# A change to a kernel

A Trainium2 kernel in raw Bass. Each change is traced through the code before it is run; then its result is given, and at the end why.

## The inputs

From the reference program:

~~~python
D_MODEL = 1024
BATCH = 1
SEQ = 2048
DEPTH = 2
DEC_BATCH = 8
DEC_SEQ = 4
PAST_LEN = 4096
PAGE_SIZE = 128
N_MIXERS = 2
N_A = (DEPTH + 1) // 2
N_B = DEPTH // 2
D_PLE = 256
EPS = 1e-6
D_RNN = D_MODEL
N_LRU_BLOCKS = 8
LRU_BLOCK = D_RNN // N_LRU_BLOCKS
CONV_W = 4
LRU_C = 8.0
HEAD_DIM = 64
N_HEADS = D_MODEL // HEAD_DIM
N_KV = N_HEADS // 4
GROUP = N_HEADS // N_KV
Q_W = N_HEADS * HEAD_DIM
KV_W = N_KV * HEAD_DIM
D_ATT = Q_W
WINDOW = 128
BLOCK = 128
ALIBI_MAX = 8.0
NEG_INF = -1e30
kernel_name = 'hybrid_rglru_swa_sink_decoder_step'
_drawn_inputs = setup_inputs
def setup_inputs(seed: int = 0) -> dict:
    key = jax.random.key(seed)
    ks = jax.random.split(key, 26)
    def nrm(k, shape, scale):
        return jax.random.normal(k, shape, jnp.float32) * scale
    a0 = jax.random.uniform(ks[20], (N_A, D_RNN), jnp.float32, 0.9, 0.999)
    s0 = a0 ** (1.0 / LRU_C)
    return {
        'x_prompt': nrm(ks[0], (BATCH, SEQ, D_MODEL), 1.0),
        'x_sample': nrm(ks[1], (DEC_BATCH, DEC_SEQ, D_MODEL), 1.0),
        'p_prompt': nrm(ks[2], (DEPTH, BATCH, SEQ, D_PLE), 1.0),
        'p_sample': nrm(ks[3], (DEPTH, DEC_BATCH, DEC_SEQ, D_PLE), 1.0),
        'state_lru_h': nrm(ks[4], (N_A, DEC_BATCH, D_RNN), 0.5),
        'state_conv': nrm(ks[5], (N_A, DEC_BATCH, CONV_W - 1, D_RNN), 1.0),
        'cache_k': nrm(ks[6], (N_B, DEC_BATCH, WINDOW, N_KV, HEAD_DIM), 1.0),
        'cache_v': nrm(ks[7], (N_B, DEC_BATCH, WINDOW, N_KV, HEAD_DIM), 1.0),
        'norm_g': 1.0 + nrm(ks[8], (DEPTH, D_MODEL), 0.02),
        'final_norm_g': 1.0 + nrm(ks[9], (D_MODEL,), 0.02),
        'ple_norm_g': 1.0 + nrm(ks[10], (DEPTH, D_MODEL), 0.02),
        'w_ple_gate': nrm(ks[11], (DEPTH, D_MODEL, D_MODEL), D_MODEL ** -0.5),
        'w_ple_proj': nrm(ks[12], (DEPTH, D_PLE, D_MODEL), D_PLE ** -0.5),
        'w_in_a': nrm(ks[13], (N_A, D_MODEL, 2 * D_RNN), D_MODEL ** -0.5),
        'conv_w_a': nrm(ks[14], (N_A, CONV_W, D_RNN), CONV_W ** -0.5),
        'conv_b_a': nrm(ks[15], (N_A, D_RNN), 0.01),
        'w_rgate': nrm(ks[16], (N_A, N_LRU_BLOCKS, LRU_BLOCK, LRU_BLOCK), LRU_BLOCK ** -0.5),
        'b_rgate': nrm(ks[17], (N_A, D_RNN), 0.01),
        'w_igate': nrm(ks[18], (N_A, N_LRU_BLOCKS, LRU_BLOCK, LRU_BLOCK), LRU_BLOCK ** -0.5),
        'b_igate': nrm(ks[19], (N_A, D_RNN), 0.01),
        'lru_lambda': jnp.log(s0) - jnp.log1p(-s0),
        'w_out_a': nrm(ks[21], (N_A, D_RNN, D_MODEL), D_RNN ** -0.5),
        'w_in_b': nrm(ks[22], (N_B, D_MODEL, Q_W + 2 * KV_W + D_ATT), D_MODEL ** -0.5),
        'sinks': nrm(ks[23], (N_B, N_HEADS), 0.5),
        'w_out_b': nrm(ks[24], (N_B, D_ATT, D_MODEL), D_ATT ** -0.5),
    }
def setup_inputs(seed=0):
    import zlib
    import numpy as np
    out = dict(_drawn_inputs(seed))
    spreads = {}
    factors = {'final_norm_g': 8.11, 'ple_norm_g': 29.313, 'b_rgate': 8.0, 'b_igate': 8.0, 'sinks': 7.054}
    for name, (base, spread) in spreads.items():
        noise = np.random.default_rng([zlib.crc32(name.encode()), seed]).standard_normal(out[name].shape)
        drawn = base * np.exp(spread * noise) if base else spread * noise
        out[name] = jnp.asarray(drawn.astype(out[name].dtype))
    for name, factor in factors.items():
        out[name] = (out[name] * factor).astype(out[name].dtype)
    return out
~~~

## The kernel

This version passes the check below. Parts that the changes do not touch are left out, as marked.

~~~python
from contextlib import ExitStack
import concourse.bass as bass
from concourse import mybir
F32 = mybir.dt.float32
F32R = mybir.dt.float32r
ALU = mybir.AluOpType
ACT = mybir.ActivationFunctionType
AX_X = mybir.AxisListType.X
D = 1024
KT = D // 128
SEQ = 2048
GROUPS = 4
TP = SEQ // GROUPS
NSEQ, ST = 8, 4
SG = NSEQ // GROUPS
TS = SG * ST
T = TP + TS
C = T // 2
TB = C - TS
TAPS = 4
PREV = TAPS - 1
SEG = PREV + ST
PAD = 2
FLAT = TP + PAD + SG * SEG
XBW = FLAT + PREV
S0 = TP + PAD
NH, HD, NKV = 16, 64, 4
WIN = 128
BLK = 128
NB = TP // BLK
NU = NB * NKV
SW = WIN + ST
EPS = 1e-6
MASKED = 1e33
ORDER = [("X", 0), ("X", 1), ("X", 2)]
# ... lines 36 to 51 left out
Z1 = len(ORDER)
for _m in range(KT):
    ORDER += [("z", _m), ("p", _m)]
NBLK = len(ORDER)
AT = {b: c for c, b in enumerate(ORDER)}
RING, STAGE = 4, 2
AHEAD = RING - 1
assert NBLK % RING == 0 and NBLK % STAGE == 0
FILL = (KT - 2) * KT // NU
WHOLE = {max(0, -(-KT * (j - 1) // FILL) - 1): j for j in range(1, KT)}
RI_BEFORE = {2: 0, 3: 1}
RI_BEFORE.update({2 * n: n for n in range(2, KT)})
PAIR = []
_turn = 0
for _b in ORDER:
    if _b[0] in "Pp" or _b == ("v", 0):
# ... lines 68 to 71 left out
def before_in_pair(c):
    return next(p for p in range(c - 1, c - NBLK - 1, -1) if PAIR[p % NBLK] == PAIR[c])
FREE_HEAD = 4
def is_small(c):
    return ORDER[c % NBLK][0] in "Pp"
def slope(head):
    return 2.0 ** (-8.0 * (head + 1) / NH)
V_G0, V_G1, V_P0, V_P1, V_FIN = 0, 8, 16, 24, 32
V_CW, V_CB, V_BR, V_BI, V_LAM, V_SINK, V_SINKS = 40, 72, 80, 88, 96, 104, 120
NVEC = 124
N_IN0, N_FIN, N_PL0, N_IN1, N_PL1 = range(5)
NORMS = 5
DVE_CHAIN, ACT_CHAIN = 130, 8
class Stage:
    def __init__(self, nc, ctx, name, per, head=0, step=1):
        self.sem = ctx.enter_context(nc.semaphore(name))
        self.per, self.head, self.step = per, head, step
    def at(self, g, n):
        if isinstance(g, tuple):
            g, n = g[0], n + g[1] * self.per
        assert (isinstance(g, int) and g) or self.head + n > 0
        return g * (self.per * self.step) + (self.head + n) * self.step
def build(nc, A):
    ctx = ExitStack()
    with ctx:
        base = 16512
        place = [base]
        def sb_at(name, shape, dt, offset):
            return nc.alloc_sbuf_tensor_at(name, [128] + list(shape), dt, offset=offset)
        def sb(name, shape, dt=F32):
            n = 4
            for s in shape:
                n *= s
            off = place[0]
            place[0] += (n + 31) // 32 * 32
            return sb_at(name, shape, dt, off)
        H = sb("resid", [KT, T])
        a_at = place[0]
        Ahi = sb("a_hi", [KT, T], F32R)
        Alo = sb("a_lo", [KT, T], F32R)
        Bhi = sb("b_hi", [KT, T], F32R)
        Blo = sb("b_lo", [KT, T], F32R)
        Q = sb_at("q", [KT, T], F32, a_at)
        LR = sb("lru_or_o", [4, FLAT])
# ... lines 116 to 118 left out
        KS = sb_at("ks", [2, SG, SW], F32, p_at)
        KSX = sb_at("ks_swapped", [2, SG, SW], F32, p_at + 4 * 2 * SG * SW)
        VS = sb_at("vs", [SG, NKV * HD], F32, p_at + 8 * 2 * SG * SW)
        VN = sb_at("vs_new", [SG, NKV * HD], F32, p_at + 8 * 2 * SG * SW + 4 * SG * NKV * HD)
        assert 8 * 2 * SG * SW + 8 * SG * NKV * HD <= 16 * T
        WH = sb("w_hi", [RING, KT, 128], F32R)
        WL = sb("w_lo", [RING, KT, 128], F32R)
        WS = sb("w_stage", [STAGE, KT, 128])
        WRI = sb("w_ri", [2 * KT, 128])
        K = sb("k", [2, BLK + TP])
        KX = sb("k_swapped", [2, BLK + TP])
        V = sb("v", [1 + NB, NKV * HD])
        t_at = place[0]
        XB = sb("conv_in", [2, XBW])
        XC = sb("conv_out", [2, FLAT])
        TR = sb("gate_r", [FLAT])
        AA = sb("decay", [FLAT])
        TH = sb("decay_th", [FLAT])
        TI = sb("gate_i", [FLAT])
        SC = sb_at("scores", [3, 4, 2 * BLK], F32, t_at)
        PT = sb_at("probs_t", [2, 4 * BLK], F32, t_at + 12288)
        VT = sb_at("v_t", [2, T], F32, t_at)
        PS_ = sb_at("p_stage", [2, T], F32, t_at)
        XS = sb_at("x_stage", [2, T], F32, t_at + 8 * T)
        assert 16384 <= place[0] - t_at and 16 * T <= place[0] - t_at
        GH = sb("gate_half", [2, T])
        TG = sb("gate_tanh", [3, T])
        R = sb("inv_rms", [T])
        RN = sb("inv_rms_in0", [T])
        SQ = sb("square", [2, T])
        ACC = sb("square_sum", [T])
        ACCN = sb("square_sum_in0", [T])
        DIST = sb("dist", [2 * BLK])
        DIST0 = sb("dist_first", [2 * BLK])
        TBS = sb("bias_s", [2, SG * SW])
        IDN = sb("identity", [128])
        ONE = sb("ones", [128])
        VEC = sb("vec", [NVEC])
        C1 = sb("lru_c", [2, KT])
        EPT = sb("eps", [1])
        QS = sb("qs", [SG, NKV, 32])
        OS = sb("os", [KT, TS])
        HC = sb("h_carry", [KT])
        HST = sb("h_state", [KT, SG])
        HSO = sb("h_state_out", [KT, SG])
        CC = sb("conv_carry", [KT, PREV])
        CST = sb("conv_state", [KT, SG, PREV])
        CSO = sb("conv_state_out", [KT, SG, PREV])
        MX = sb("row_max", [4, 4])
        NM = sb("row_max_neg", [4, 4])
        ES = sb("sink_exp", [4, 4])
        DEN = sb("row_sum", [4, 4])
        SP = sb("softplus_tmp", [6, KT])
        assert place[0] <= nc.sbuf_usable_end, place[0]
        PSUM = ctx.enter_context(nc.psum_tensor("psum", [128, 8, 512], F32))
        def pair(p):
            return PSUM[:, 2 * p:2 * p + 2, 0:C]
        def halves(ap):
            return ap.rearrange("p (a c) -> p a c", a=2)
        def samples(ap):
            return ap.rearrange("p (s t) -> p s t", t=ST)
        def segments(ap):
            return ap.rearrange("p (s w) -> p s w", w=SEG)
        def square_of(o, k):
            return LR[:, k % 2, 0:T] if o == "in0" else SQ[:, k % 2, :]
        def stage(name, per, head=0, step=1):
            return Stage(nc, ctx, name, per, head, step)
        consts_in = stage("consts_in", 0, step=16)
# ... lines 187 to 192 left out
        proj_done = stage("proj_done", NBLK, head=1)
        proj_free = stage("proj_free", NBLK, head=FREE_HEAD)
        x_in = [stage(f"x_in{i}", KT // 2, step=16) for i in range(2)]
        h_in = stage("h_in", 1, head=1, step=16)
        state_in = stage("state_in", 2, step=16)
        state_out = stage("state_out", 2, step=16)
        p_in = stage("p_in", 2, step=16)
# ... lines 200 to 202 left out
        y_out = stage("y_out", 1, step=16)
        end_out = stage("end_out", 0, step=16)
        ops = ("in0", "y0", "pl0", "in1", "y1", "pl1")
        hi = {o: stage(o + "_hi", KT) for o in ops}
        lo = {o: stage(o + "_lo", KT) for o in ops}
# ... lines 208 to 214 left out
        y_fin = stage("y_fin", KT)
# ... lines 216 to 243 left out
        def _(sp):
            def load_weights(g, j):
                if not (isinstance(g, int) and j < STAGE):
                    sp.wait_ge(w_lo.sem, w_lo.at(g, j - STAGE + 1))
                c, s = j % NBLK, j % STAGE
                if is_small(c):
                    n = KT * (ORDER[c][0] == "p") + ORDER[c][1]
                    sp.dma_start(WS[:, s, 0:2, :], A["w_small"][n]).then_inc(w_in[s].sem, 16)
                else:
                    n = sum(not is_small(x) for x in range(c))
                    sp.dma_start(WS[:, s, :, :], A["w_big"][n]).then_inc(w_in[s].sem, 16)
            def group_of(ap, g):
                if isinstance(g, int):
                    return ap[g]
                v = ap[bass.ds(g, 1)]
                if len(ap.shape) == 3:
                    return v.rearrange("a p x -> (a p) x")
                if len(ap.shape) == 4:
                    return v.rearrange("a p x y -> (a p) x y")
                return v.rearrange("a p x y z -> (a p) x y z")
            def load_x(g, k, group):
                if k >= 2 or not isinstance(g, int):
                    sp.wait_ge(lo["in0"].sem, lo["in0"].at(g, k - 1))
                sp.dma_start(XS[:, k % 2, :], group_of(A["x"], group)[:, k, :]).then_inc(x_in[k % 2].sem, 16)
            load_x(0, 0, 0)
            load_x(0, 1, 0)
            for dst, src in ((VEC[:], A["vec"]), (DIST[:], A["dist"][0]), (DIST0[:], A["dist"][1]),
                             (TBS[:], A["bias_s"]), (IDN[:], A["ident"]), (WRI[:], A["w_ri"])):
                sp.dma_start(dst, src).then_inc(consts_in.sem, 16)
            for j in range(STAGE):
                load_weights(0, j)
            sp.dma_start(H[:], A["x"][0]).then_inc(h_in.sem, 16)
            for k in range(2, KT):
                load_x(0, k, 0)
            for j in range(STAGE, AHEAD):
                load_weights(0, j)
            with sp.Fori(0, GROUPS) as g:
                for c in range(NBLK):
                    load_weights(g, c + AHEAD)
                    if c == 0:
                        sp.dma_start(CST[:], group_of(A["conv_state"], g)).then_inc(state_in.sem, 16)
                        sp.dma_start(HST[:], group_of(A["h_state"], g)).then_inc(state_in.sem, 16)
                    if c == 11:
                        sp.wait_ge(y_fin.sem, y_fin.at(g, KT))
                        sp.dma_start(group_of(A["y_out"], g), H[:]).then_inc(y_out.sem, 16)
                    if c == 14:
                        sp.wait_ge(y_out.sem, y_out.at(g, 1))
                        sp.dma_start(H[:], group_of(A["x"], g)).then_inc(h_in.sem, 16)
                    if c == O0 + 4:
                        sp.wait_ge(proj_done.sem, proj_done.at(g, O0 + 1))
                        sp.dma_start(PS_[:], group_of(A["p0"], g)).then_inc(p_in.sem, 16)
                        sp.dma_start(group_of(A["h_state_out"], g), HSO[:]).then_inc(state_out.sem, 16)
                        sp.dma_start(group_of(A["conv_state_out"], g), CSO[:]).then_inc(state_out.sem, 16)
                    if c == L1 + 3:
                        sp.wait_ge(proj_done.sem, proj_done.at(g, L1))
                        sp.dma_start(KS[:, :, :, 0:WIN], group_of(A["k_cache"], g)).then_inc(ks_in.sem, 16)
                        sp.dma_start(KSX[:, :, :, 0:WIN], group_of(A["k_cache_x"], g)).then_inc(ks_in.sem, 16)
                        sp.dma_start(VS[:], group_of(A["v_cache"], g)).then_inc(ks_in.sem, 16)
                    if c == Q1 + 1:
                        sp.wait_ge(proj_free.sem, proj_free.at(g, AT["k", 1] + 1))
                        for a in (0, 64):
                            b = 64 - a
# ... lines 306 to 315 left out
                    if c == O1 + 4:
                        sp.wait_ge(proj_done.sem, proj_done.at(g, O1 + 1))
                        sp.dma_start(PS_[:], group_of(A["p1"], g)).then_inc(p_in.sem, 16)
                    if c == O1 + 5:
                        load_x((g, 1), 0, g + 1)
                        load_x((g, 1), 1, g + 1)
                    if c > Z1 and (c - Z1) % 2 and (c - Z1) // 2 + 2 < KT:
                        load_x((g, 1), (c - Z1) // 2 + 2, g + 1)
            sp.wait_ge(y_fin.sem, y_fin.at(GROUPS, KT))
            sp.dma_start(A["y_out"][GROUPS], H[:]).then_inc(end_out.sem, 16)
            sp.wait_ge(carry_done.sem, carry_done.at(GROUPS, 0))
            sp.dma_start(A["h_out"], HC[:]).then_inc(end_out.sem, 16)
            sp.dma_start(A["conv_out"], CC[:]).then_inc(end_out.sem, 16)
            sp.dma_start(A["k_out"], K[:, :, 0:BLK]).then_inc(end_out.sem, 16)
            sp.dma_start(A["v_out"], V[:, 0, :]).then_inc(end_out.sem, 16)
            sp.wait_ge(end_out.sem, 5 * 16)
            sp.wait_ge(y_out.sem, y_out.at(GROUPS, 0))
            sp.wait_ge(state_out.sem, state_out.at(GROUPS, 0))
            sp.wait_ge(kv_out.sem, kv_out.at(GROUPS, 0))
            for j in range(AHEAD):
                sp.wait_ge(w_in[j % STAGE].sem, w_in[j % STAGE].at(GROUPS, j // STAGE + 1))
        @block.gpsimd
        def _(pool):
            def split_low(g, j):
                n = 2 if is_small(j) else KT
                pool.wait_ge(w_hi.sem, w_hi.at(g, j + 1))
                nc.gpsimd.tensor_tensor(WL[:, j % RING, 0:n, :], WS[:, j % STAGE, 0:n, :],
                                        WH[:, j % RING, 0:n, :].bitcast(F32), ALU.subtract).then_inc(w_lo.sem, 1)
            def add_square(g, o, k):
                acc = ACCN if o == "in0" else ACC
                pool.wait_ge(squared[o].sem, squared[o].at(g, k + 1))
                if k >= 2:
                    pool.wait_ge(added[o].sem, added[o].at(g, k - 1))
                nc.gpsimd.tensor_tensor(acc[:], acc[:], square_of(o, k), ALU.add).then_inc(added[o].sem, 1)
            def y_value(g, o, i, t):
                pool.wait_ge(silu_done.sem, silu_done.at(g, i + 1))
                tg = TG[:, t % 3]
                if o == "y0":
                    nc.gpsimd.tensor_tensor(tg[:, 0:TP], tg[:, 0:TP], LR[:, t % 4, 0:TP], ALU.mult)
                    ins = nc.gpsimd.tensor_tensor(samples(tg[:, TP:T]), samples(tg[:, TP:T]),
                                                  segments(LR[:, t % 4, S0:])[:, :, PREV:], ALU.mult)
                else:
                    pool.wait_ge(o_read.sem, o_read.at(g, 4 * (t // 2) + NB))
                    nc.gpsimd.tensor_tensor(tg[:, 0:TP], tg[:, 0:TP], LR[:, t % 4, 0:TP], ALU.mult)
                    ins = nc.gpsimd.tensor_tensor(tg[:, TP:T], tg[:, TP:T], OS[:, t, :], ALU.mult)
                ins.then_inc(y_val[o].sem, 1)
            def y_low(g, o, t, dst_lo, dst_hi):
                pool.wait_ge(hi[o].sem, hi[o].at(g, t + 1))
                nc.gpsimd.tensor_tensor(dst_lo[:, t, :], TG[:, t % 3, :], dst_hi[:, t, :].bitcast(F32),
                                        ALU.subtract).then_inc(lo[o].sem, 1)
            nc.gpsimd.memset(ONE[:], 1.0).then_inc(memset_done.sem, 1)
            for t in (HC, CC, K, KX, V, QS):
                nc.gpsimd.memset(t[:], 0.0).then_inc(memset_done.sem, 1)
            nc.gpsimd.memset(ACC[:], 0.0).then_inc(added["fin"].sem, 1)
            nc.gpsimd.memset(EPT[:], EPS).then_inc(memset_done.sem, 1)
            for j in range(STAGE):
                split_low(0, j)
            for k in range(1, KT):
                add_square(0, "in0", k)
            for j in range(STAGE, AHEAD):
                split_low(0, j)
            with pool.Fori(0, GROUPS) as g:
                for c in range(NBLK):
# ... lines 379 to 390 left out
                            for t in (2 * kv, 2 * kv + 1):
                                y_low(g, "y1", t, Alo, Ahi)
                        continue
                    sum_first = m and kind in "Oo" or kind in "Pp"
                    if not kind or not sum_first:
                        split_low(g, c + AHEAD)
                    if m and kind in "Oo":
                        add_square(g, "pl0" if kind == "O" else "pl1", m)
                    if kind == "P" and m > 1:
                        add_square(g, "in1", m - 1)
                    if kind == "P" and m == KT - 1:
                        add_square(g, "in1", m)
                    if kind == "p":
                        if m > 1:
                            add_square(g, "fin", m - 1)
                        if m < KT - 1:
                            add_square((g, 1), "in0", m + 1)
                    if kind and sum_first:
                        split_low(g, c + AHEAD)
                add_square(g, "fin", KT - 2)
                add_square(g, "fin", KT - 1)
        @block.scalar
        def _(act):
            chain = [0]
            def link(g, ins):
                chain[0] += 1
                ins.then_inc(act_chain.sem, 1)
                act.wait_ge(act_chain.sem, act_chain.at(g, chain[0]))
            def split_high(g, j):
                act.wait_ge(w_in[j % STAGE].sem, w_in[j % STAGE].at(g, j // STAGE + 1))
                if not (isinstance(g, int) and j < RING):
                    act.wait_ge(proj_done.sem, proj_done.at(g, j - RING + 1))
                n = 2 if is_small(j) else KT
                nc.scalar.activation(WH[:, j % RING, 0:n, :], WS[:, j % STAGE, 0:n, :], ACT.Copy).then_inc(w_hi.sem, 1)
            def square(g, o, k, src):
                acc = ACCN if o == "in0" else ACC
                if k > 2:
                    act.wait_ge(added[o].sem, added[o].at(g, k - 2))
                nc.scalar.activation(acc[:] if k == 0 else square_of(o, k), src, ACT.Square).then_inc(squared[o].sem, 1)
            def scaled_high(g, o, k, dst, src, col):
                nc.scalar.activation(dst, src, ACT.Copy, scale=VEC[:, col:col + 1]).then_inc(hi[o].sem, 1)
            def x_tile(g, k):
                act.wait_ge(x_in[k % 2].sem, x_in[k % 2].at(g, k // 2 + 1))
                square(g, "in0", k, XS[:, k % 2, :])
                scaled_high(g, "in0", k, Ahi[:, k, :], XS[:, k % 2, :], V_G0 + k)
            def root(g, n, banks, dst):
                act.wait_ge(ms_done.sem, ms_done.at(g, n + 1))
                nc.scalar.activation(halves(dst), PSUM[:, banks:banks + 2, 0:C], ACT.Sqrt, scale=1.0 / D,
                                     bias=EPT[:, 0:1]).then_inc(root_done.sem, 1)
            def gate_tanh(g, c, o=None):
                t = ORDER[c][1]
                act.wait_ge(proj_free.sem, proj_free.at(g, c + 1))
                if o and t >= 3:
                    act.wait_ge(lo[o].sem, lo[o].at(g, t - 2))
                nc.scalar.activation(TG[:, t % 3 if o else t % 2, :], GH[:, t % 2, :], ACT.Tanh).then_inc(tanh_done.sem, 1)
            def gates(g, n):
                act.wait_ge(ri_done.sem, ri_done.at(g, n + 1))
                if n:
                    act.wait_ge(lru_done.sem, lru_done.at(g, n))
                hw = FLAT // 2
                two = lambda ap: ap.rearrange("p (a c) -> p a c", a=2)
                nc.scalar.activation(two(TI[:]), PSUM[:, 6:8, 0:hw], ACT.Tanh, scale=0.5,
                                     bias=VEC[:, V_BI + n:V_BI + n + 1])
                nc.scalar.activation(two(TR[:]), PSUM[:, 4:6, 0:hw], ACT.Tanh, scale=0.5,
                                     bias=VEC[:, V_BR + n:V_BR + n + 1]).then_inc(ri_read.sem, 1)
                act.wait_ge(ri_read.sem, ri_read.at(g, n + 1))
                nc.scalar.activation(TH[:], TR[:], ACT.Tanh, scale=C1[:, 1, n:n + 1], bias=C1[:, 1, n:n + 1])
                link(g, nc.scalar.activation(AA[:], TR[:], ACT.Exp, scale=C1[:, 0, n:n + 1], bias=C1[:, 0, n:n + 1]))
                nc.scalar.activation(TR[:], AA[:], ACT.Square).then_inc(decay_done.sem, 1)
            def decay_root(g, n):
                act.wait_ge(q2_done.sem, q2_done.at(g, n + 1))
                nc.scalar.activation(TR[:], TR[:], ACT.Sqrt, scale=0.25).then_inc(q2_root.sem, 1)
            def y_high(g, o, t, dst):
                act.wait_ge(y_val[o].sem, y_val[o].at(g, t + 1))
                nc.scalar.activation(dst[:, t, :], TG[:, t % 3, :], ACT.Copy).then_inc(hi[o].sem, 1)
            def exps(g, ev, sc, width):
                s = ev if ev == 0 else 1 + (ev - 1) % 3
                act.wait_ge(nm_ready.sem, nm_ready.at(g, ev + 1))
                for i in range(4):
                    nc.scalar.activation(sc[:, i, 0:width], sc[:, i, 0:width], ACT.Exp, bias=NM[:, s, i:i + 1],
                                         accum_out=DEN[:, s, i:i + 1])
                nc.scalar.activation(ES[:, s, :], ES[:, s, :], ACT.Exp).then_inc(exp_done.sem, 1)
            act.wait_ge(consts_in.sem, 6 * 16)
            act.wait_ge(dve_setup.sem, 2)
            nc.scalar.activation(SP[:, 1, :], SP[:, 0, :], ACT.Exp, scale=-1.0).then_inc(act_setup.sem, 1)
            act.wait_ge(dve_setup.sem, 3)
            act.wait_ge(memset_done.sem, 8)
            for j in range(STAGE):
                split_high(0, j)
            for k in range(KT):
                x_tile(0, k)
            for j in range(STAGE, AHEAD):
                split_high(0, j)
            with act.Fori(0, GROUPS) as g:
                chain[0] = 0
                for c in range(NBLK):
# ... lines 487 to 501 left out
                    if kind in "Oo":
                        o, V_P, dst = ("pl0", V_P0, Ahi) if kind == "O" else ("pl1", V_P1, Bhi)
                        act.wait_ge(proj_free.sem, proj_free.at(g, c + 1))
                        square(g, o, m, H[:, m, :])
                        scaled_high(g, o, m, dst[:, m, :], H[:, m, :], V_P + m)
# ... lines 507 to 526 left out
                        act.wait_ge(h_new["fin"].sem, h_new["fin"].at(g, m + 1))
# ... lines 528 to 570 left out
        def _(dve):
            v = nc.vector
            chain = [0]
            def link(g, ins):
                chain[0] += 1
                ins.then_inc(dve_chain.sem, 1)
                dve.wait_ge(dve_chain.sem, dve_chain.at(g, chain[0]))
            def product(g, c):
                dve.wait_ge(proj_done.sem, proj_done.at(g, c + 1))
            def low(g, o, k, dst_lo, dst_hi, src, col):
                dve.wait_ge(hi[o].sem, hi[o].at(g, k + 1))
                v.scalar_tensor_tensor(dst_lo[:, k, :], src, VEC[:, col:col + 1], dst_hi[:, k, :].bitcast(F32),
                                       ALU.mult, ALU.subtract).then_inc(lo[o].sem, 1)
            def inverse(g, n, dst):
                dve.wait_ge(root_done.sem, root_done.at(g, n + 1))
                link(g, v.reciprocal(dst, dst))
# ... lines 587 to 612 left out
            def recur(g, n):
                dve.wait_ge(decay_done.sem, decay_done.at(g, n + 1))
                v.scalar_tensor_tensor(TR[:], TR[:], 1.0, TH[:], ALU.add, ALU.mult).then_inc(q2_done.sem, 1)
                dve.wait_ge(xc_done.sem, xc_done.at(g, n + 1))
                v.scalar_tensor_tensor(TI[:], TI[:], 1.0, XC[:, n % 2, :], ALU.add, ALU.mult)
                link(g, v.memset(segments(AA[:, S0:])[:, :, PREV - 1], 0.0))
                dve.wait_ge(q2_root.sem, q2_root.at(g, n + 1))
                link(g, v.tensor_tensor(TI[:], TI[:], TR[:], ALU.mult))
                link(g, v.tensor_copy(segments(TI[:, S0:])[:, :, PREV - 1], HST[:, n]))
                if n >= 4:
                    dve.wait_ge(y_val["y0"].sem, y_val["y0"].at(g, n - 3))
                link(g, v.tensor_tensor_scan(LR[:, n % 4, :], AA[:], TI[:], HC[:, n:n + 1], ALU.mult, ALU.add))
                v.tensor_copy(HSO[:, n], segments(LR[:, n % 4, S0:])[:, :, SEG - 1])
                v.tensor_copy(HC[:, n:n + 1], LR[:, n % 4, TP - 1:TP]).then_inc(lru_done.sem, 1)
            def half_gate(g, c, slot, r):
                product(g, c)
                v.scalar_tensor_tensor(halves(GH[:, slot, :]), pair(PAIR[c]), 0.5, halves(r), ALU.mult,
                                       ALU.mult).then_inc(proj_free.sem, 1)
            def silu(g, i):
                dve.wait_ge(tanh_done.sem, tanh_done.at(g, (i if i < KT else i + KT) + 1))
                tg = TG[:, i % KT % 3, :]
                v.scalar_tensor_tensor(tg, tg, 1.0, GH[:, i % 2, :], ALU.add, ALU.mult)\
                 .then_inc(silu_done.sem, 1)
            def embed(g, c, i, m, o):
                s = m % 2
                dve.wait_ge(tanh_done.sem, tanh_done.at(g, i + 1))
                product(g, c + 1)
                v.scalar_tensor_tensor(halves(GH[:, s, :]), halves(TG[:, s, :]), 1.0, pair(3), ALU.add,
                                       ALU.mult).then_inc(proj_free.sem, 1)
                dve.wait_ge(proj_free.sem, proj_free.at(g, c + 2))
                v.scalar_tensor_tensor(H[:, m, :], GH[:, s, :], 0.5, H[:, m, :], ALU.mult, ALU.add)\
                 .then_inc(h_new[o].sem, 1)
            def final(g, k):
                v.scalar_tensor_tensor(H[:, k, :], H[:, k, :], VEC[:, V_FIN + k:V_FIN + k + 1], R[:], ALU.mult,
                                       ALU.mult).then_inc(y_fin.sem, 1)
            def row_max(g, ev, sc, sink):
                s = ev if ev == 0 else 1 + (ev - 1) % 3
                link(g, v.tensor_reduce(MX[:, s, :], sc, AX_X, ALU.max))
                link(g, v.tensor_tensor(MX[:, s, :], MX[:, s, :], VEC[:, sink:sink + 4], ALU.max))
                v.tensor_scalar(NM[:, s, :], MX[:, s, :], -1.0, None, ALU.mult)
                v.tensor_tensor(ES[:, s, :], VEC[:, sink:sink + 4], MX[:, s, :], ALU.subtract).then_inc(nm_ready.sem, 1)
            def scores(g, u):
                kv, b = divmod(u, NB)
                sc = SC[:, u % 3]
                dve.wait_ge(s_done.sem, s_done.at(g, u + 2))
                for i in range(4):
                    ins = v.scalar_tensor_tensor(sc[:, i, :], DIST[:] if b else DIST0[:],
                                                 -slope(4 * kv + 2 * (i % 2) + i // 2),
                                                 PSUM[:, 4 + i // 2, (i % 2) * 2 * BLK:(i % 2 + 1) * 2 * BLK],
                                                 ALU.mult, ALU.add)
                ins.then_inc(s_read.sem, 1)
                dve.wait_ge(s_read.sem, s_read.at(g, u + 2))
                row_max(g, u + 1, sc, V_SINK + 4 * kv)
            def divide(g, ev, sc, width):
                s = ev if ev == 0 else 1 + (ev - 1) % 3
                dve.wait_ge(exp_done.sem, exp_done.at(g, ev + 1))
                link(g, v.tensor_tensor(DEN[:, s, :], DEN[:, s, :], ES[:, s, :], ALU.add))
                link(g, v.reciprocal(DEN[:, s, :], DEN[:, s, :]))
                for i in range(4):
                    ins = v.tensor_scalar(sc[:, i, 0:width], sc[:, i, 0:width], DEN[:, s, i:i + 1], None, ALU.mult)
                ins.then_inc(p_ready.sem, 1)
            n_set = [0]
            def setup(ins):
                n_set[0] += 1
                ins.then_inc(dve_setup.sem, 1)
                dve.wait_ge(dve_setup.sem, n_set[0])
            dve.wait_ge(consts_in.sem, 6 * 16)
            dve.wait_ge(h_in.sem, 16)
            dve.wait_ge(memset_done.sem, 8)
            lam = VEC[:, V_LAM:V_LAM + KT]
            setup(v.tensor_scalar(SP[:, 5, :], lam, -1.0, None, ALU.mult))
            setup(v.tensor_tensor(SP[:, 0, :], lam, SP[:, 5, :], ALU.max))
            setup(v.tensor_scalar(VEC[:, V_BR:V_BR + 2 * KT], VEC[:, V_BR:V_BR + 2 * KT], 0.5, None, ALU.mult))
            dve.wait_ge(act_setup.sem, 1)
            y = SP[:, 1, :]
            setup(v.tensor_scalar(SP[:, 2, :], y, 2.0, None, ALU.add))
            setup(v.reciprocal(SP[:, 2, :], SP[:, 2, :]))
            setup(v.tensor_tensor(SP[:, 2, :], SP[:, 2, :], y, ALU.mult))
# ... lines 691 to 697 left out
            setup(v.scalar_tensor_tensor(q, q, 2.0, SP[:, 5, :], ALU.mult, ALU.add))
            setup(v.tensor_scalar(C1[:, 0, :], q, -4.0, None, ALU.mult))
            setup(v.tensor_scalar(C1[:, 1, :], q, 4.0, None, ALU.mult))
            for n in range(FREE_HEAD):
                v.memset(SP[:, n, :], 0.0).then_inc(proj_free.sem, 1)
            for k in range(KT):
                low(0, "in0", k, Alo, Ahi, XS[:, k % 2, :], V_G0 + k)
            with dve.Fori(0, GROUPS) as g:
                chain[0] = 0
                dve.wait_ge(lo["in0"].sem, lo["in0"].at(g, KT))
                link(g, v.memset(XB[:, :, PREV + TP:PREV + S0], 0.0))
                for c in range(NBLK):
                    kind, m = ORDER[c]
                    if kind == "g":
                        continue
                    if c in RI_BEFORE:
                        recur(g, RI_BEFORE[c])
                    if kind == "X":
                        conv(g, m, PAIR[c])
# ... lines 717 to 725 left out
                    if kind in "Oo":
                        o, V_P, dl, dh = ("pl0", V_P0, Alo, Ahi) if kind == "O" else ("pl1", V_P1, Blo, Bhi)
                        if c == O0:
                            dve.wait_ge(h_in.sem, h_in.at(g, 1))
                        product(g, c)
                        v.tensor_tensor(halves(H[:, m, :]), pair(PAIR[c]), halves(H[:, m, :]), ALU.add)\
                         .then_inc(proj_free.sem, 1)
                        if m:
                            low(g, o, m - 1, dl, dh, H[:, m - 1, :], V_P + m - 1)
# ... lines 735 to 816 left out
        def _(pe):
# ... lines 818 to 833 left out
            def mean_square(g, o, acc, roots):
                pe.wait_ge(added[o].sem, added[o].at(g, KT - 1))
                if roots:
                    pe.wait_ge(root_done.sem, root_done.at(g, roots))
                for a in range(2):
                    ins = nc.tensor.matmul(PSUM[:, 4 + a, 0:C], ONE[:], acc[:, a * C:(a + 1) * C], start=True, stop=True)
                ins.then_inc(ms_done.sem, 1)
            def final_sum(g):
                pe.wait_ge(added["fin"].sem, added["fin"].at(g, 0))
                pe.wait_ge(proj_free.sem, proj_free.at(g, 0))
                for a in range(2):
                    ins = nc.tensor.matmul(PSUM[:, 6 + a, 0:C], ONE[:], ACC[:, a * C:(a + 1) * C], start=True, stop=True)
                ins.then_inc(ms_done.sem, 1)
            def static_wait():
                pe.wait_ge(memset_done.sem, 8)
            def gate_products(g, n):
                pe.wait_ge(xc_done.sem, xc_done.at(g, n + 1))
                if n == 0:
                    pe.wait_ge(root_done.sem, root_done.at(g, N_FIN + 1))
                else:
                    pe.wait_ge(ri_read.sem, ri_read.at(g, n))
                hw = FLAT // 2
                for w in range(2):
                    for a in range(2):
                        ins = nc.tensor.matmul(PSUM[:, 4 + 2 * w + a, 0:hw], WRI[:, w * KT + n, :],
                                               XC[:, n % 2, a * hw:(a + 1) * hw], start=True, stop=True)
                ins.then_inc(ri_done.sem, 1)
            def turn_values(g, t):
                pe.wait_ge(proj_free.sem, proj_free.at(g, AT["v", t] + 1))
                if t == 0:
                    pe.wait_ge(root_done.sem, root_done.at(g, N_IN1 + 1))
                for b in range(NB):
                    nc.tensor.transpose(PSUM[:, 6 + t, b * 128:(b + 1) * 128], VT[:, t, b * BLK:(b + 1) * BLK], IDN[:])
                for s in range(SG):
                    ins = nc.tensor.matmul(PSUM[0:ST, 4 + t, s * 128:(s + 1) * 128],
                                           VT[:, t, TP + s * ST:TP + (s + 1) * ST], IDN[:], start=True, stop=True)
                ins.then_inc(v_turned.sem, 1)
            def key_half(kv, par):
                return kv % 2 == par
            def unit_scores(g, u):
                kv, b = divmod(u, NB)
                pe.wait_ge(s_read.sem, s_read.at(g, u + 1))
                for j in range(2):
                    for par in range(2):
                        h0 = 64 * par
                        keys = K if key_half(kv, par) else KX
                        ins = nc.tensor.matmul(PSUM[:, 4 + par, j * 2 * BLK:(j + 1) * 2 * BLK],
                                               Q[h0:h0 + 64, 2 * kv + j, b * BLK:(b + 1) * BLK],
                                               keys[h0:h0 + 64, kv // 2, b * BLK:(b + 2) * BLK], start=True, stop=True)
                ins.then_inc(s_done.sem, 1)
            def unit_turn(g, u):
                pe.wait_ge(p_ready.sem, p_ready.at(g, u + 2))
                if u:
                    pe.wait_ge(o_read.sem, o_read.at(g, u))
                else:
                    pe.wait_ge(os_read.sem, os_read.at(g, 1))
                for h in range(2):
                    for i in range(4):
                        ins = nc.tensor.transpose(PSUM[:, 6 + h, i * BLK:(i + 1) * BLK],
                                                  SC[:, u % 3, i, h * BLK:(h + 1) * BLK], IDN[:])
                ins.then_inc(t_done.sem, 1)
            def unit_values(g, u):
                kv, b = divmod(u, NB)
                pe.wait_ge(pt_ready.sem, pt_ready.at(g, u + 2))
                static_wait()
                for par in range(2):
                    for h in range(2):
                        ins = nc.tensor.matmul(PSUM[64 * par:64 * par + 64, 6, 0:2 * BLK],
                                               V[:, b + h, kv * HD:(kv + 1) * HD],
                                               PT[:, h, 2 * par * BLK:2 * (par + 1) * BLK], start=(h == 0), stop=(h == 1))
                ins.then_inc(o_done.sem, 1)
            def sample_scores(g):
                for kv in range(NKV):
                    for s in range(SG):
                        for par in range(2):
                            h0 = 64 * par
                            keys = KS if key_half(kv, par) else KSX
                            ins = nc.tensor.matmul(PSUM[32 * kv:32 * kv + 32, 4 + par, s * SW:(s + 1) * SW],
                                                   QS[h0:h0 + 64, s, kv, :], keys[h0:h0 + 64, kv // 2, s, :],
                                                   start=True, stop=True)
                ins.then_inc(s_done.sem, 1)
            def sample_turn(g):
                pe.wait_ge(p_ready.sem, p_ready.at(g, 1))
                ss = SC[:, 2].rearrange("p a b -> p (a b)")
                for i in range(4):
                    nc.tensor.transpose(PSUM[:, 6, i * 128:(i + 1) * 128], ss[:, i * SW:i * SW + WIN], IDN[:])
                for i in range(4):
                    ins = nc.tensor.matmul(PSUM[0:ST, 7, i * 128:(i + 1) * 128], ss[:, i * SW + WIN:(i + 1) * SW],
                                           IDN[:], start=True, stop=True)
                ins.then_inc(t_done.sem, 1)
            def sample_values(g):
                pe.wait_ge(pt_ready.sem, pt_ready.at(g, 1))
                static_wait()
                out = PSUM[:, 6, 0:KT * TS].rearrange("p (m s t) -> p m s t", m=KT, s=SG)
# ... lines 928 to 934 left out
                            ins = nc.tensor.matmul(o, VN[0:ST, s, kv * HD:(kv + 1) * HD], PT[0:ST, 1, cols],
                                                   start=False, stop=True)
                ins.then_inc(o_done.sem, 1)
            pe.wait_ge(consts_in.sem, 6 * 16)
            pe.wait_ge(memset_done.sem, 8)
            nc.tensor.matmul(PSUM[:, 0, 0:128], ONE[:], ONE[:], start=True, stop=True).then_inc(proj_done.sem, 1)
            with pe.Fori(0, GROUPS) as g:
                for c in range(NBLK):
                    kind, m = ORDER[c]
                    if c in RI_BEFORE:
                        gate_products(g, RI_BEFORE[c])
                    if c == G1 - 1:
                        pe.wait_ge(k_swapped.sem, k_swapped.at(g, 4))
                        pe.wait_ge(ks_in.sem, ks_in.at(g, 3))
                        pe.wait_ge(v_ready.sem, v_ready.at(g, 2))
                    if c < 2:
                        ready = None if c else lo["in0"]
# ... lines 952 to 967 left out
                    elif kind in "Pp":
                        if m == 0:
                            pe.wait_ge(p_lo.sem, p_lo.at(g, 1 + (kind == "p")))
                        project(g, c, Phi, Plo, None)
                    elif kind in "Zzkvq":
# ... lines 973 to 1011 left out
def kernel(**inputs):
# ... lines 1013 to 1016 left out
    def by_group(prompt, sample, extra=0):
        f = prompt.shape[-1]
        out = np.zeros((GROUPS + extra, T, f), np.float32)
        out[:GROUPS, :TP] = prompt.reshape(GROUPS, TP, f)
        out[:GROUPS, TP:] = sample.reshape(GROUPS, TS, f)
        return np.ascontiguousarray(out.reshape(-1, T, f // 128, 128).transpose(0, 3, 2, 1))
    def w_block(w, m):
        return w[:, m * 128:(m + 1) * 128].reshape(-1, 128, 128).transpose(1, 0, 2)
# ... lines 1025 to 1031 left out
    def cols(v):
        return v.reshape(KT, 128).T
# ... lines 1034 to 1047 left out
    vec = np.concatenate(
        [cols(i["norm_g"][0]), cols(i["norm_g"][1]), cols(i["ple_norm_g"][0]), cols(i["ple_norm_g"][1]),
         cols(i["final_norm_g"])] + [cols(i["conv_w_a"][0][k]) for k in range(TAPS)]
        + [cols(i[n][0]) for n in ("conv_b_a", "b_rgate", "b_igate", "lru_lambda")]
        + [np.broadcast_to(sinks[heads], (128, NH)), np.repeat(sinks[row_head], SG, axis=1)], axis=1)
    q, s = np.arange(BLK)[:, None], np.arange(2 * BLK)[None]
    d = BLK + q - s
    dist = np.where((d >= 0) & (d < WIN), d, MASKED).astype(np.float32)
# ... lines 1056 to 1079 left out
    aps = {k: nc.dram_tensor(k, v.shape, F32, kind="ExternalInput").ap() for k, v in arrays.items()}
    aps.update({k: nc.dram_tensor(k, v, F32, kind="ExternalOutput").ap() for k, v in outs.items()})
# ... lines 1082 to 1097 left out
~~~

## The check

Each version is built for the chip and then run in the instruction-level simulator with its race detector on. The run must end, and the outputs must be finite and agree with the reference within bounds. A version can fail by a data race, a semaphore race, a deadlock, NaN or inf, wrong values, a read of memory that it has not written, or a refusal by the build. The simulator fills memory that was never written with NaN and refuses most reads of bytes that still belong to an earlier tile.

## Change 1, to the kernel above

~~~diff
--- before.py
+++ after.py
@@ -55,12 +55,15 @@
 NBLK = len(ORDER)
 AT = {b: c for c, b in enumerate(ORDER)}
 RING, STAGE = 4, 2
+X_PARTS = 4
 AHEAD = RING - 1
 assert NBLK % RING == 0 and NBLK % STAGE == 0
 FILL = (KT - 2) * KT // NU
 WHOLE = {max(0, -(-KT * (j - 1) // FILL) - 1): j for j in range(1, KT)}
 RI_BEFORE = {2: 0, 3: 1}
 RI_BEFORE.update({2 * n: n for n in range(2, KT)})
+RI_FIRST = min(RI_BEFORE)
+CONSTS = 5
 PAIR = []
 _turn = 0
 for _b in ORDER:
@@ -193,7 +196,9 @@
         proj_done = stage("proj_done", NBLK, head=1)
         proj_free = stage("proj_free", NBLK, head=FREE_HEAD)
         x_in = [stage(f"x_in{i}", KT // 2, step=16) for i in range(2)]
-        h_in = stage("h_in", 1, head=1, step=16)
+        h_in = stage("h_in", 1, step=16)
+        vec_in = stage("vec_in", 0, step=16)
+        first_in = [stage(f"first_in{i}", 0, step=16) for i in range(X_PARTS)]
         state_in = stage("state_in", 2, step=16)
         state_out = stage("state_out", 2, step=16)
         p_in = stage("p_in", 2, step=16)
@@ -261,20 +266,19 @@
                 if len(ap.shape) == 4:
                     return v.rearrange("a p x y -> (a p) x y")
                 return v.rearrange("a p x y z -> (a p) x y z")
-            def load_x(g, k, group):
-                if k >= 2 or not isinstance(g, int):
-                    sp.wait_ge(lo["in0"].sem, lo["in0"].at(g, k - 1))
-                sp.dma_start(XS[:, k % 2, :], group_of(A["x"], group)[:, k, :]).then_inc(x_in[k % 2].sem, 16)
-            load_x(0, 0, 0)
-            load_x(0, 1, 0)
-            for dst, src in ((VEC[:], A["vec"]), (DIST[:], A["dist"][0]), (DIST0[:], A["dist"][1]),
+            def load_x(g, k):
+                if k >= 2:
+                    sp.wait_ge(lo["in0"].sem, lo["in0"].at((g, 1), k - 1))
+                sp.dma_start(XS[:, k % 2, :], group_of(A["x"], g + 1)[:, k, :]).then_inc(x_in[k % 2].sem, 16)
+            sp.dma_start(VEC[:], A["vec"]).then_inc(vec_in.sem, 16)
+            load_weights(0, 0)
+            for i in range(X_PARTS):
+                sp.dma_start(H[:, 2 * i:2 * i + 2, :], A["x"][0][:, 2 * i:2 * i + 2, :]).then_inc(first_in[i].sem, 16)
+                if i == 1:
+                    load_weights(0, 1)
+            for dst, src in ((DIST[:], A["dist"][0]), (DIST0[:], A["dist"][1]),
                              (TBS[:], A["bias_s"]), (IDN[:], A["ident"]), (WRI[:], A["w_ri"])):
                 sp.dma_start(dst, src).then_inc(consts_in.sem, 16)
-            for j in range(STAGE):
-                load_weights(0, j)
-            sp.dma_start(H[:], A["x"][0]).then_inc(h_in.sem, 16)
-            for k in range(2, KT):
-                load_x(0, k, 0)
             for j in range(STAGE, AHEAD):
                 load_weights(0, j)
             with sp.Fori(0, GROUPS) as g:
@@ -317,18 +321,19 @@
                         sp.wait_ge(proj_done.sem, proj_done.at(g, O1 + 1))
                         sp.dma_start(PS_[:], group_of(A["p1"], g)).then_inc(p_in.sem, 16)
                     if c == O1 + 5:
-                        load_x((g, 1), 0, g + 1)
-                        load_x((g, 1), 1, g + 1)
+                        load_x(g, 0)
+                        load_x(g, 1)
                     if c > Z1 and (c - Z1) % 2 and (c - Z1) // 2 + 2 < KT:
-                        load_x((g, 1), (c - Z1) // 2 + 2, g + 1)
-            sp.wait_ge(y_fin.sem, y_fin.at(GROUPS, KT))
-            sp.dma_start(A["y_out"][GROUPS], H[:]).then_inc(end_out.sem, 16)
+                        load_x(g, (c - Z1) // 2 + 2)
             sp.wait_ge(carry_done.sem, carry_done.at(GROUPS, 0))
             sp.dma_start(A["h_out"], HC[:]).then_inc(end_out.sem, 16)
             sp.dma_start(A["conv_out"], CC[:]).then_inc(end_out.sem, 16)
             sp.dma_start(A["k_out"], K[:, :, 0:BLK]).then_inc(end_out.sem, 16)
             sp.dma_start(A["v_out"], V[:, 0, :]).then_inc(end_out.sem, 16)
-            sp.wait_ge(end_out.sem, 5 * 16)
+            for i in range(X_PARTS):
+                sp.wait_ge(y_fin.sem, y_fin.at(GROUPS, 2 * i + 2))
+                sp.dma_start(A["y_out"][GROUPS][:, 2 * i:2 * i + 2, :], H[:, 2 * i:2 * i + 2, :]).then_inc(end_out.sem, 16)
+            sp.wait_ge(end_out.sem, (4 + X_PARTS) * 16)
             sp.wait_ge(y_out.sem, y_out.at(GROUPS, 0))
             sp.wait_ge(state_out.sem, state_out.at(GROUPS, 0))
             sp.wait_ge(kv_out.sem, kv_out.at(GROUPS, 0))
@@ -368,10 +373,11 @@
                 nc.gpsimd.memset(t[:], 0.0).then_inc(memset_done.sem, 1)
             nc.gpsimd.memset(ACC[:], 0.0).then_inc(added["fin"].sem, 1)
             nc.gpsimd.memset(EPT[:], EPS).then_inc(memset_done.sem, 1)
-            for j in range(STAGE):
-                split_low(0, j)
+            split_low(0, 0)
             for k in range(1, KT):
                 add_square(0, "in0", k)
+                if k == 3:
+                    split_low(0, 1)
             for j in range(STAGE, AHEAD):
                 split_low(0, j)
             with pool.Fori(0, GROUPS) as g:
@@ -391,23 +397,24 @@
                             for t in (2 * kv, 2 * kv + 1):
                                 y_low(g, "y1", t, Alo, Ahi)
                         continue
-                    sum_first = m and kind in "Oo" or kind in "Pp"
+                    sum_first = m and kind in "Oo" or kind in "Pp" or kind in "Zz" and m == KT - 1
                     if not kind or not sum_first:
                         split_low(g, c + AHEAD)
                     if m and kind in "Oo":
                         add_square(g, "pl0" if kind == "O" else "pl1", m)
-                    if kind == "P" and m > 1:
+                    if kind == "P" and 1 < m < KT - 1:
                         add_square(g, "in1", m - 1)
                     if kind == "P" and m == KT - 1:
                         add_square(g, "in1", m)
+                    if kind in "Zz" and kind and m == KT - 1:
+                        add_square(g, "in1" if kind == "Z" else "fin", m - 1)
                     if kind == "p":
-                        if m > 1:
+                        if 1 < m < KT - 1:
                             add_square(g, "fin", m - 1)
                         if m < KT - 1:
                             add_square((g, 1), "in0", m + 1)
                     if kind and sum_first:
                         split_low(g, c + AHEAD)
-                add_square(g, "fin", KT - 2)
                 add_square(g, "fin", KT - 1)
         @block.scalar
         def _(act):
@@ -430,9 +437,14 @@
             def scaled_high(g, o, k, dst, src, col):
                 nc.scalar.activation(dst, src, ACT.Copy, scale=VEC[:, col:col + 1]).then_inc(hi[o].sem, 1)
             def x_tile(g, k):
-                act.wait_ge(x_in[k % 2].sem, x_in[k % 2].at(g, k // 2 + 1))
-                square(g, "in0", k, XS[:, k % 2, :])
-                scaled_high(g, "in0", k, Ahi[:, k, :], XS[:, k % 2, :], V_G0 + k)
+                if isinstance(g, int):
+                    act.wait_ge(first_in[k // 2].sem, 16)
+                    src = H[:, k, :]
+                else:
+                    act.wait_ge(x_in[k % 2].sem, x_in[k % 2].at(g[0], k // 2 + 1))
+                    src = XS[:, k % 2, :]
+                scaled_high(g, "in0", k, Ahi[:, k, :], src, V_G0 + k)
+                square(g, "in0", k, src)
             def root(g, n, banks, dst):
                 act.wait_ge(ms_done.sem, ms_done.at(g, n + 1))
                 nc.scalar.activation(halves(dst), PSUM[:, banks:banks + 2, 0:C], ACT.Sqrt, scale=1.0 / D,
@@ -470,15 +482,16 @@
                     nc.scalar.activation(sc[:, i, 0:width], sc[:, i, 0:width], ACT.Exp, bias=NM[:, s, i:i + 1],
                                          accum_out=DEN[:, s, i:i + 1])
                 nc.scalar.activation(ES[:, s, :], ES[:, s, :], ACT.Exp).then_inc(exp_done.sem, 1)
-            act.wait_ge(consts_in.sem, 6 * 16)
             act.wait_ge(dve_setup.sem, 2)
             nc.scalar.activation(SP[:, 1, :], SP[:, 0, :], ACT.Exp, scale=-1.0).then_inc(act_setup.sem, 1)
             act.wait_ge(dve_setup.sem, 3)
             act.wait_ge(memset_done.sem, 8)
-            for j in range(STAGE):
-                split_high(0, j)
+            act.wait_ge(vec_in.sem, 16)
+            split_high(0, 0)
             for k in range(KT):
                 x_tile(0, k)
+                if k == 3:
+                    split_high(0, 1)
             for j in range(STAGE, AHEAD):
                 split_high(0, j)
             with act.Fori(0, GROUPS) as g:
@@ -676,14 +689,16 @@
                 n_set[0] += 1
                 ins.then_inc(dve_setup.sem, 1)
                 dve.wait_ge(dve_setup.sem, n_set[0])
-            dve.wait_ge(consts_in.sem, 6 * 16)
-            dve.wait_ge(h_in.sem, 16)
-            dve.wait_ge(memset_done.sem, 8)
+            for n in range(FREE_HEAD):
+                v.memset(MX[:, n, :], 0.0).then_inc(proj_free.sem, 1)
+            dve.wait_ge(vec_in.sem, 16)
             lam = VEC[:, V_LAM:V_LAM + KT]
             setup(v.tensor_scalar(SP[:, 5, :], lam, -1.0, None, ALU.mult))
             setup(v.tensor_tensor(SP[:, 0, :], lam, SP[:, 5, :], ALU.max))
             setup(v.tensor_scalar(VEC[:, V_BR:V_BR + 2 * KT], VEC[:, V_BR:V_BR + 2 * KT], 0.5, None, ALU.mult))
             dve.wait_ge(act_setup.sem, 1)
+            for k in range(KT):
+                low(0, "in0", k, Alo, Ahi, H[:, k, :], V_G0 + k)
             y = SP[:, 1, :]
             setup(v.tensor_scalar(SP[:, 2, :], y, 2.0, None, ALU.add))
             setup(v.reciprocal(SP[:, 2, :], SP[:, 2, :]))
@@ -698,10 +713,7 @@
             setup(v.scalar_tensor_tensor(q, q, 2.0, SP[:, 5, :], ALU.mult, ALU.add))
             setup(v.tensor_scalar(C1[:, 0, :], q, -4.0, None, ALU.mult))
             setup(v.tensor_scalar(C1[:, 1, :], q, 4.0, None, ALU.mult))
-            for n in range(FREE_HEAD):
-                v.memset(SP[:, n, :], 0.0).then_inc(proj_free.sem, 1)
-            for k in range(KT):
-                low(0, "in0", k, Alo, Ahi, XS[:, k % 2, :], V_G0 + k)
+            dve.wait_ge(memset_done.sem, 8)
             with dve.Fori(0, GROUPS) as g:
                 chain[0] = 0
                 dve.wait_ge(lo["in0"].sem, lo["in0"].at(g, KT))
@@ -710,6 +722,8 @@
                     kind, m = ORDER[c]
                     if kind == "g":
                         continue
+                    if c == 0:
+                        dve.wait_ge(consts_in.sem, CONSTS * 16)
                     if c in RI_BEFORE:
                         recur(g, RI_BEFORE[c])
                     if kind == "X":
@@ -935,12 +949,13 @@
                             ins = nc.tensor.matmul(o, VN[0:ST, s, kv * HD:(kv + 1) * HD], PT[0:ST, 1, cols],
                                                    start=False, stop=True)
                 ins.then_inc(o_done.sem, 1)
-            pe.wait_ge(consts_in.sem, 6 * 16)
             pe.wait_ge(memset_done.sem, 8)
             nc.tensor.matmul(PSUM[:, 0, 0:128], ONE[:], ONE[:], start=True, stop=True).then_inc(proj_done.sem, 1)
             with pe.Fori(0, GROUPS) as g:
                 for c in range(NBLK):
                     kind, m = ORDER[c]
+                    if c == RI_FIRST:
+                        pe.wait_ge(consts_in.sem, CONSTS * 16)
                     if c in RI_BEFORE:
                         gate_products(g, RI_BEFORE[c])
                     if c == G1 - 1:
~~~

### Trace

1. The hunks, in order.
- Constants: `X_PARTS = 4`, `RI_FIRST` (2), `CONSTS = 5`.
- Semaphores: `h_in` loses its head; `vec_in` and four `first_in` are new.
- SP prologue: group 0 goes into `H` in four two-tile parts, no longer through `XS`. `load_x` now serves only the loop and drops its wait for k<2.
- SP tail: `y_out` leaves in four parts, after the carry outputs.
- Pool: `split_low(0,1)` moves after k=3; the adds for index 6 of `in1` and `fin` move to the block of kind Z/z with m=7.
- ACT: `x_tile` reads `H` or `XS`, with `scaled_high` now before `square`. The `consts_in` wait goes and `vec_in` arrives.
- DVE: free-head memsets go to `MX`, the lows move earlier and read `H`, and two waits move.
- PE: the `consts_in` wait moves to c==2.

2. `h_in`. `dve.wait_ge(h_in.sem, h_in.at(g, 1))` is now 16(g+1): 16 at g=0, 64 at g=3. The only increment left is the SP load at c==14, one per trip, so the values match. Group 0's first fill of `H` is counted by `first_in` instead.

3. Does DVE touch `H` before its data is in? `low` waits `hi[o].at(g,k+1)`, and ACT raised that after `act.wait_ge(first_in[k // 2].sem, 16)`. Each `first_in` has one DMA of 16, so 16 means complete. After eight lows DVE is ordered behind all four parts, so `final` in trip 0 finds finite data. Its result goes to `y_out[0]`; the true outputs are read from index 1 on.

4. Could `final` overwrite `H[:,7,:]` while ACT's `square(7)`, now issued after `hi`, still reads it? `final` uses `R`, from `inverse`, which waits `root_done`. The in0 mean square needs seven adds, and add 7 waits `squared` 8. ACT is a strict FIFO as the Trainium skill's TensorE page states, and the roots follow the squares in its stream. The final root precedes the scaling, so the square is over.

5. `x_in` counts. Formerly four prologue loads per semaphore were offset by the tuple `(g,1)`; now the wait is `x_in[k%2].at(g[0], k//2+1)`. Trip 0, k=7: 64. Trip 3, k=0: (12+1)·16 = 208. Four DMAs per semaphore per trip agree.

6. `load_x` for k=0,1 has lost its `lo` wait. It sits at SP c==O1+5, after `proj_done.at(g, O1+1)` at O1+4. That product lies far beyond the projections that consumed all lows and the in0 rms, whose square sum needed all eight squares. So tiles 6 and 7 of the earlier use are finished. The earlier alias (`SC`) rests on the same unchanged wait.

7. Loop reuse of `XS`: `load_x(g,k)` waits tile k-2's low, count 8(g+1)+k-1. Low implies `hi`. Formerly `square` preceded `scaled_high`, so `hi` covered both reads of `XS`; now `square(k-2)` is issued after it. What orders the DMA after that read? At SP c=Z1+2m+1 the load is k=m+2, needing square(m). `load_weights(g,c+3)` also waits `w_lo` count c+2, so pool has finished block c+1's low half. If pool handled block c in trip c, that split would follow `add_square((g,1),"in0",m)` for m≥1, and the square would be over.

8. Correction to step 7: the old code adds `fin` 6 both in `p` with m=7 and after the loop unless pool lags by one block; `kind` may also be empty. The lagged reading makes the counts exact: 1..5 in the loop, 6 and 7 after. With the lag, the adds ahead of that split cover at most square(m-1), so they do not close it. Another path is DVE's place for `low((g,1),"in0",m)`. `embed` waits `tanh_done` for z block m. If ACT issues x_tile(m) before that tanh, and DVE runs low(m) after that embed, the square is covered by FIFO order. Those calls lie in lines left out, so this point stays open.

9. `XS` against later owners. T=520 and FLAT=528: `XS` spans bytes 4160..8320 from `t_at`, over the end of `XB` row 1 and most of `XC`. The opening `memset` of `XB` columns 515:517 in row 1 hits bytes 4184..4192, in `XS` row 0, tile 6. DVE waited all eight lows, and `hi` 8 comes after square(6) on ACT. `conv`'s body is left out, but convolution input is normalised data, hence depends on `RN` and so on square 7.

10. Does dropping the prologue `XS` load expose unwritten bytes? `XB` row 0 never lay under `XS`, and row 1 is handled alike. `XC` bytes 8320..8480 (row 1, elements 488..527, pad included) were never under it either, and passed. Nothing in that area lived on the accident.

11. Pool counts under the lag. `fin`: `p` gives 1..5, z7 gives 6, the tail gives 7. `in1`: P gives 1..5, Z7 gives 6, P7 gives 7. An empty `kind` is guarded by `kind and`, and its `split_low` still runs once. Deadlock question: the split for c+3 now waits for `squared` 7, made from block P6 or p6, whose weights were split trips earlier. ACT on the way needs splits no later than c+2, already done. No cycle forms.

12. Prologue order. ACT: split 0, tiles 0..3, split 1. Square 3 waits `added` 1, and pool has issued add 1 after split 0. SP's load 2 waits `w_lo` 1, then `WS` slot 0 is free. DVE waits `act_setup` 1; ACT's Exp needs `dve_setup` 2, which needs only `vec_in`. It proceeds.

13. Constants. `VEC` is covered by `vec_in` on DVE and ACT. DVE's scaling of `V_BR` columns is followed by ACT's `dve_setup` 3 wait. The other five DMAs total 80: DVE waits 80 at c==0, PE at c==2 before the first `WRI` use; `IDN` is used later. `MX` is [4,4], so `MX[:, n, :]` for n<4 is in bounds, and its next writer is much later on DVE behind completion waits.

14. Tail. `end_out`: 4+4 DMAs make 128, the waited value. `y_fin.at(4, 2i+2)` is 34, 36, 38, 40 and `final` runs k in order. Carry outputs no longer follow `y_fin`, but SP has waited `carry_done` and `w_lo` for next-group blocks, which put every carry writer behind it.

15. Forecast: a pass is likelier. The riskiest new access is `square`'s late read of `XS` against `load_x(g,k)`; the printed closing line is `sp.wait_ge(lo["in0"].sem, lo["in0"].at((g, 1), k - 1))`, sufficient if the hidden DVE low follows the later tanh. Should that fail, the failure would be a data race.

Verdict before the run: it passes the check (chance of passing: 68 in 100).

### Result

The version failed with a data race.

~~~text
RaceCondition: Single-core race (core 0)
WRITE(x_stage_79) without proper synchronization with prior op READ(x_stage_79) which is Activation instruction #357, but this WRITE is only synchronized with Activation instructions through #356. The current op is SDMA packets on HWDGE queue of SP (qSPDynamicHW) engines 0,1,2,3,4,5,6,7,8,9,10,11,12,13,14,15 (#103 on engine 0).
Prior Instruction I-2306 : ACT Activation out=[dt.float32@square_sum_in0_86_set:[[520, 128], [1, 520]]] in=[dt.float32@x_stage_79_set:[[1040, 128], [1, 520]], 0, 1, 0] func=ActivationFunctionType.Square  update:S[sq_in0]++1
Current Instruction I-497 :  SP DMACopy out=[dt.float32@x_stage_79_set:[[1040, 128], [1, 520]], R64[SP_bcreg0_lo:SP_bcreg0_hi]] in=[dt.float32@x_set:R[SP_tmp_495][[4160, 128], [1, 520]], R64[SP_bcreg0_lo:SP_bcreg0_hi]] queue=qSPDynamicHW mode=Copy oob_is_err=True cce_op=AluOpType.bypass single_packet=False ant_dge_precooked=True  update:S[x_in0]+=16
~~~

## Trying a fix

Steps 7, 8 and 15 left this pair open. ACT #357 reads `XS` and writes `square_sum_in0`, which `square` does only for k=0. The later SP DMA is therefore `load_x(g, 2)`, refilling slot 0 at c=Z1+1. It waits for `lo` of tile 0, and that low waits only for `hi`, raised by #356. The change put `scaled_high` before `square`, so `hi` no longer covers the square. The repair must order the refill after `sq_in0` as well as after DVE's low. A wait in `load_x` supplies this and keeps the early `hi`; swapping the calls back would give that up. Loads 0 and 1 are covered through the in0 sum, and the reads of `H` through the roots.

~~~diff
--- before.py
+++ after.py
@@ -270,4 +270,5 @@
                 if k >= 2:
                     sp.wait_ge(lo["in0"].sem, lo["in0"].at((g, 1), k - 1))
+                    sp.wait_ge(squared["in0"].sem, squared["in0"].at((g, 1), k - 1))
                 sp.dma_start(XS[:, k % 2, :], group_of(A["x"], g + 1)[:, k, :]).then_inc(x_in[k % 2].sem, 16)
             sp.dma_start(VEC[:], A["vec"]).then_inc(vec_in.sem, 16)
~~~

Square k-2 brings `squared["in0"]` to count k-1 of the next group, by the same tuple arithmetic that Pool's `add_square((g, 1), "in0", m + 1)` uses. ACT raises it in order, so later increments follow the counted ones. The old order put each square before `hi`, so its wait chain already included the square and no new deadlock is expected. The remaining risk is a second fault, perhaps in the moved adds or the tail. A pass is likely. Chance of passing: 85 in 100.

The patched version passed the check.

The run confirms that one added wait on `squared["in0"]` removes the race and that the rest of change 1 passes the check, though the patched version was not run on a chip. The wait cures the fault: it names the read left uncovered. It gives up the refill's freedom to start before the square ends, and keeps the early `hi`. Another place is `x_tile`, with `square` put before `scaled_high`, at the cost of that early signal.

## Why change 1 failed

A wait on the increment of a ScalarE activation covers that activation and those the engine issued earlier, nothing it issued later; the message and the code show it. Before change 1 the signalling read came last, and ScalarE is strict FIFO by the Trainium skill's PSUM page, so one wait covered both reads. A chip was exposed too in the failing version, since no printed wait ordered the read before the overwrite. Timing may hide it (not run).

The trace in hindsight. Step 7 asked the right question, what orders the DMA after the later read, but sought cover through `w_lo` and the pool's adds, and only "for m≥1". That argument left out the first load with a wait, m=0. Pool's in0 adds begin at index 1, because tile 0's square goes straight into `ACCN`; so no add waits on that square alone.

Step 8 dropped the pool path under its lagged reading, which is right for tile 0, then left open whether a tanh and an `embed` might order DVE's low behind the square. Such an order need not name the square, but the calls are in left-out lines. For tile 0 the message settles it: the refill is synchronized only through #356, so no such order held. Step 15 turned that open point into a pass, although it named this access and a data race as the alternative.

The numbers recounted hold: `x_in` 208, the `XB` pad at bytes 4184..4192, the end of `XS` at 8320, `end_out` 128. The patched version showed no second fault.

To carry over. When two reads of one buffer on an engine are swapped and only one of them feeds the chain that frees the buffer, check that the signalling read is still the last issued, or that some other wait, direct or through a chain, puts the overwrite behind the other read, starting with the first tile.
